# A change to a kernel

A Trainium2 kernel in Tile for eight cores. Each change is traced through the code before it is run; then its result is given, and at the end why.

## The inputs

From the reference program:

~~~python
D_MODEL = 1024
BATCH = 1
SEQ = 1024
DEPTH = 1
GRID_W = 64
CTX_LEN = 256
D_MIX = D_MODEL
D_ATTN = D_MIX // 2
D_CONV = D_MIX - D_ATTN
HEAD_DIM = 64
N_HEADS = D_ATTN // HEAD_DIM
WIN_H = 8
WIN_W = 16
CONV_K = 3
ROPE_THETA = 10000.0
RMS_EPS = 1e-6
SPLIT_POINTS = (D_ATTN, 2 * D_ATTN, 3 * D_ATTN, 4 * D_ATTN,
                4 * D_ATTN + D_CONV, 4 * D_ATTN + 2 * D_CONV, 4 * D_ATTN + 3 * D_CONV)
D_IN = 4 * D_ATTN + 4 * D_CONV
kernel_name = "hybrid_natten_shortconv_dit_block"
_drawn_inputs = setup_float32
def setup_float32(seed: int = 0) -> dict:
    key = jax.random.key(0)
    ks = jax.random.split(key, 14)
    f32 = jnp.float32
    x = jax.random.normal(ks[0], (BATCH, SEQ, D_MODEL), f32)
    c = jax.random.normal(ks[1], (BATCH, D_MODEL), f32)
    ctx = jax.random.normal(ks[2], (BATCH, CTX_LEN, D_MODEL), f32)
    c_ctx = jax.random.normal(ks[3], (D_MODEL,), f32)
    w_ada = jax.random.normal(ks[4], (DEPTH, D_MODEL, 3 * D_MODEL), f32) * (0.5 * D_MODEL ** -0.5)
    b_ada = jax.random.normal(ks[5], (DEPTH, 3 * D_MODEL), f32) * 0.01
    norm_g = 1.0 + 0.1 * jax.random.normal(ks[6], (DEPTH, D_MODEL), f32)
    w_in = jax.random.normal(ks[7], (DEPTH, D_MODEL, D_IN), f32) * D_MODEL ** -0.5
    q_norm_g = 1.0 + 0.1 * jax.random.normal(ks[8], (DEPTH, HEAD_DIM), f32)
    k_norm_g = 1.0 + 0.1 * jax.random.normal(ks[9], (DEPTH, HEAD_DIM), f32)
    rpb = 0.1 * jax.random.normal(ks[10], (DEPTH, N_HEADS, 2 * WIN_H - 1, 2 * WIN_W - 1), f32)
    conv_w = jax.random.normal(ks[11], (DEPTH, CONV_K, D_CONV), f32) * CONV_K ** -0.5
    conv_b = 0.01 * jax.random.normal(ks[12], (DEPTH, D_CONV), f32)
    w_out = jax.random.normal(ks[13], (DEPTH, D_MIX, D_MODEL), f32) * D_MIX ** -0.5
    return {"x": x, "c": c, "ctx": ctx, "c_ctx": c_ctx, "w_ada": w_ada, "b_ada": b_ada,
            "norm_g": norm_g, "w_in": w_in, "q_norm_g": q_norm_g, "k_norm_g": k_norm_g,
            "rpb": rpb, "conv_w": conv_w, "conv_b": conv_b, "w_out": w_out}
def setup_float32(seed=0):
    import zlib
    import numpy as np
    out = dict(_drawn_inputs(seed))
    spreads = {}
    factors = {'ctx': 6.223,
     'b_ada': 7.052,
     'q_norm_g': 8.0,
     'k_norm_g': 8.0,
     'rpb': 50.423,
     'conv_b': 36.693}
    for name, (base, spread) in spreads.items():
        noise = np.random.default_rng([zlib.crc32(name.encode()), seed]).standard_normal(out[name].shape)
        drawn = base * np.exp(spread * noise) if base else spread * noise
        out[name] = __import__('jax').numpy.asarray(drawn.astype(out[name].dtype))
    for name, factor in factors.items():
        out[name] = (out[name] * factor).astype(out[name].dtype)
    return out
def setup_inputs():
    return {k: jnp.asarray(v).astype(jnp.bfloat16) for k, v in setup_float32(0).items()}
~~~

## The kernel

This version passes the check below.

~~~python
import contextlib
import ml_dtypes
import numpy as np
import concourse.bass as bass
from concourse import mybir
AF = mybir.ActivationFunctionType
ALU = mybir.AluOpType
AX = mybir.AxisListType
BF = mybir.dt.bfloat16
F32 = mybir.dt.float32
ALL8 = ("core_a", "core_b", "hbm")
NEG = -1e30
PADR = 8
KC0 = (0, 8, 24, 40)
KW = (24, 31, 31, 24)
def input_shard_spec():
    return {
        "c": (None, ALL8),
        "ctx": (None, ALL8, None),
        "c_ctx": (ALL8,),
        "w_ada": (None, ALL8, None),
        "rpb": (None, ALL8, None, None),
        "conv_w": (None, None, ALL8),
        "conv_b": (None, ALL8),
        "w_out": (None, None, ALL8),
    }
def _constants():
    ident = np.eye(128)
    perm = np.zeros((128, 128))
    for m in range(128):
        if (m // 16) % 2 == 0:
            perm[m + 16, m] = -1.0
        else:
            perm[m - 16, m] = 1.0
    ones = np.zeros((128, 128))
    ones[:64, :64] = 1.0 / 64
    ones[64:, 64:] = 1.0 / 64
    cb = np.concatenate([ident, perm, ones, ident[::-1]], 1)
    inv = 10000.0 ** (-np.arange(16) / 16.0)
    tab = np.ones((128, 2, 80))
    for p in range(128):
        d = p % 64
        f = d % 16
        if d < 32:
            ang = np.arange(16) * inv[f]
            tab[p, 0, 0:16], tab[p, 1, 0:16] = np.cos(ang), np.sin(ang)
        else:
            ang = np.arange(64) * inv[f]
            tab[p, 0, 16:80], tab[p, 1, 16:80] = np.cos(ang), np.sin(ang)
    rows, cols = np.arange(16), np.arange(64)
    rs = np.clip(rows - 4, 0, 8)
    cs = np.clip(cols - 8, 0, 48)
    qh = np.zeros((48, 16, 64))
    kh = np.zeros((48, 16, 64))
    for i in rows:
        qh[i, i, :] = 1.0
        bad = (rows < rs[i]) | (rows >= rs[i] + 8)
        kh[i, bad, :] = NEG
    for j in cols:
        b, ci = j // 16, j % 16
        r = 16 + 16 * (b % 2) + ci
        qh[r, :, j] = 1.0
        win = np.arange(KC0[b], KC0[b] + KW[b])
        bad = win[(win < cs[j]) | (win >= cs[j] + 16)]
        kh[r][:, bad] = NEG
    qh = qh.reshape(48, 2, 8, 4, 16).transpose(0, 1, 3, 2, 4)
    hot = np.concatenate([qh.reshape(48, 1024), kh.reshape(48, 1024)], 1)
    b16 = ml_dtypes.bfloat16
    return cb.astype(b16), tab.reshape(128, 160).astype(np.float32), hot.astype(b16)
def kernel(tc, ins, outs):
    nc = tc.nc
    V, S, T, G = nc.vector, nc.scalar, nc.tensor, nc.gpsimd
    out = outs[0][0]
    x = ins["x"][0]
    cb_np, tab_np, hot_np = _constants()
    cb_d = nc.inline_tensor(cb_np, name="c_mats")
    tab_d = nc.inline_tensor(tab_np, name="c_rope")
    hot_d = nc.inline_tensor(hot_np, name="c_hot")
    pad_d = nc.dram_tensor("rpb_pad", [31 * 31], BF)
    with (
        tc.sbuf_pool(name="sb", bufs=1) as sb,
        tc.sbuf_pool(name="wk", bufs=2) as wk,
        tc.manual_schedule(),
    ):
        cT = sb.tile([128, 2], BF, name="cT")
        wa = sb.tile([128, 2048], BF, name="wa")
        wg = sb.tile([128, 1024], BF, name="wg")
        xs = sb.tile([128, 1024], BF, name="xs")
        cx = sb.tile([32, 1024], BF, name="cx")
        w = sb.tile([128, 8, 8, 64], BF, name="w")
        vr = sb.tile([32, 128], BF, name="vr")
        vq = sb.tile([6, 128], BF, name="vq")
        cb = sb.tile([128, 512], BF, name="cb")
        tab = sb.tile([128, 2, 80], F32, name="tab")
        qt = sb.tile([112, 8, 128], BF, name="qt")
        kt_ = sb.tile([112, 16, 64], BF, name="kt_")
        prow = sb.tile([1, 961], BF, name="prow")
        toep = sb.tile([128, 2, 2, 372], BF, name="toep")
        wo = sb.tile([128, 8, 128], BF, name="wo")
        xres = sb.tile([128, 2, 4, 128], BF, name="xres")
        ident, perm, onesm, flip = (cb[:, i * 128 : i * 128 + 128] for i in range(4))
        mall = sb.tile([128, 8, 32], F32, name="mall")
        gall = sb.tile([128, 8], F32, name="gall")
        xall = [sb.tile([128, 8, 8, 32], BF, name=f"xall{c}") for c in range(5)]
        mixall = [sb.tile([128, 8, 4, 128], BF, name=f"mixall{t}") for t in range(2)]
        fin = [sb.tile([128, 8, 128], BF, name=f"fin{t}") for t in range(8)]
        shared = [mall, gall, *xall, *mixall, *fin]
        DEP = mybir.DependencyInfo(mybir.DependencyClass.Sync, mybir.DependencyReason.DATA)
        def after(inst, target):
            tc.add_manual_dep(inst.ins, target.ins.name, DEP, reason="load order")
        eps = sb.tile([128, 1], F32, name="eps")
        warm = sb.tile([128, 1], F32, name="warm")
        V.memset(eps[:], 1e-6)
        V.memset(vq[:], 0.0)
        V.memset(prow[:], 0.0)
        S.dma_start(out=cT[:, 0:1], in_=ins["c"].rearrange("o k -> k o"))
        S.dma_start(out=cT[:, 1:2], in_=ins["c_ctx"].rearrange("(k o) -> k o", o=1))
        S.activation(warm[:], eps[:], AF.Exp)
        G.dma_start(out=wa[:, 0:1024], in_=ins["w_ada"][0][:, 0:1024])
        pid = nc.sync.partition_id()
        xsv = x.rearrange("(c r j) d -> r c j d", c=4, r=8)
        nc.sync.dma_start(out=xs[:], in_=xsv[bass.ds(pid, 1)].rearrange("o c j d -> (o c) j d"))
        nc.sync.dma_start(out=wa[:, 1024:2048], in_=ins["w_ada"][0][:, 1024:2048])
        S.dma_start(out=cb[:], in_=cb_d[:, :])
        G.dma_start(out=vr[0:24, :], in_=ins["b_ada"][0].rearrange("(t p) -> t p", p=128))
        G.dma_start(out=vr[24:32, :], in_=ins["norm_g"][0].rearrange("(t p) -> t p", p=128))
        G.dma_start(out=cx[:], in_=ins["ctx"][0])
        G.dma_start(out=vq[0:1, 0:64], in_=ins["q_norm_g"][:, :])
        G.dma_start(out=vq[0:1, 64:128], in_=ins["k_norm_g"][:, :])
        G.dma_start(out=vq[1:2, 0:64], in_=ins["k_norm_g"][:, :])
        G.dma_start(out=vq[2:5, 64:128], in_=ins["conv_w"][0])
        G.dma_start(out=vq[5:6, 0:64], in_=ins["conv_b"][:, :])
        wv = ins["w_in"][0].rearrange("(t p) (s r j) -> p t s r j", p=128, s=8, r=8)
        slot_of = (0, 1, 2, 3, 5, 4, 7, 6)
        def load_w(s):
            return nc.sync.dma_start(out=w[:, :, slot_of[s], :], in_=wv[:, :, s, bass.ds(pid, 1), :])
        for i in range(4):
            load_w(i)
        nc.sync.dma_start(out=tab[:].rearrange("p a b -> p (a b)"), in_=tab_d[:, :])
        with tc.collective(
            replica_groups=[list(range(8))],
            shared_outs=[t[:] for t in shared],
            sems=7 + 18,
        ) as cc:
            nsem = iter(cc.sems)
            def gather(dst, src, **kw):
                s = next(nsem)
                pat = kw or {"repeat": "R p f -> S p R f"}
                inc = cc.remote_dma_broadcast_einops(dst, src, remote_sem=s, **pat)
                cc.wait_inc(s, inc, acquire=[dst])
            p1 = contextlib.ExitStack()
            ps = p1.enter_context(tc.psum_pool(name="ps1", bufs=1))
            a0_, b0_, a1_, b1_ = (ps.tile([128, 512], F32, name=n) for n in ("a0", "b0", "a1", "b1"))
            mps = ps.tile([128, 512], F32, name="mps")
            e = sb.tile([128, 2], F32, name="e")
            S.activation(e[:], cT[:], AF.Exp, scale=-1.0)
            S.activation(warm[:], eps[:], AF.Abs_reciprocal_sqrt)
            V.tensor_scalar_add(e[:], e[:], 1.0)
            V.reciprocal(e[:], e[:])
            sc = sb.tile([128, 2], BF, name="sc")
            V.tensor_mul(sc[:], e[:], cT[:])
            vps = ps.tile([128, 64], BF, name="vps", tag="x1")
            T.transpose(vps[:, 0:32], vr[:], ident[0:32, 0:32])
            for t in range(16):
                T.matmul(mps[:, 2 * t : 2 * t + 2], wa[:, t * 128 : t * 128 + 128], sc[:], start=True, stop=True)
            ssq = sb.tile([128, 4], F32, name="ssq")
            junk = sb.tile([128, 512], BF, name="junk")
            junk2 = sb.tile([128, 1024], BF, name="junk2")
            S.activation(junk2[:, 0:512], xs[:, 0:512], AF.Square, accum_out=ssq[:, 0:1])
            V.scalar_tensor_tensor(
                junk[:], xs[:, 512:1024], 1.0, xs[:, 512:1024], op0=ALU.mult, op1=ALU.mult, accum_out=ssq[:, 1:2]
            )
            V.tensor_scalar(ssq[:, 2:3], ssq[:, 1:2], 1.0 / 1024, 1e-6, op0=ALU.mult, op1=ALU.add)
            rst = sb.tile([128, 2], F32, name="rst")
            S.activation(rst[:, 0:1], ssq[:, 0:1], AF.Abs_reciprocal_sqrt, bias=ssq[:, 2:3], scale=1.0 / 1024)
            S.activation(junk2[0:32, :], cx[:], AF.Square, accum_out=ssq[0:32, 3:4])
            S.activation(rst[0:32, 1:2], ssq[0:32, 3:4], AF.Abs_reciprocal_sqrt, bias=eps[0:32, :], scale=1.0 / 1024)
            vT = sb.tile([128, 64], F32, name="vT")
            V.tensor_copy(vT[:, 0:32], vps[:, 0:32])
            b8 = sb.tile([128, 24], F32, name="b8")
            V.tensor_scalar_mul(b8[:], vT[:, 0:24], 0.125)
            V.tensor_scalar_mul(xs[:], xs[:], rst[:, 0:1])
            xps = ps.tile([128, 8, 128], BF, name="xps", tag="x0")
            for k in range(8):
                T.transpose(xps[:, k, :], xs[:, k * 128 : k * 128 + 128], ident)
            wup = ps.tile([128, 512], F32, name="wup", tag="x2")
            for i in range(5):
                T.matmul(wup[:], ident, wa[:, 0:512], start=True, stop=True)
            msb = sb.tile([128, 16, 2], F32, name="msb")
            V.tensor_tensor(
                msb[:],
                mps[:, 0:32].rearrange("p (t o) -> p t o", o=2),
                b8[:, 0:16].unsqueeze(2).to_broadcast([128, 16, 2]),
                op=ALU.add,
            )
            gather(mall[:], msb[:].rearrange("p t o -> p (t o)"))
            xc = [sb.tile([128, 8, 32], BF, name=f"xc{c}") for c in range(5)]
            def send_x(c):
                gather(xall[c][:].rearrange("p r k j -> p r (k j)"), xc[c][:].rearrange("p k j -> p (k j)"))
            for c in range(4):
                V.tensor_copy(xc[c][:], xps[:, :, 32 * c : 32 * c + 32])
                send_x(c)
            V.tensor_scalar_mul(cx[:], cx[:], rst[0:32, 1:2])
            cps = ps.tile([128, 8, 32], BF, name="cps", tag="x2")
            for k in range(8):
                T.transpose(cps[:, k, :], cx[:, k * 128 : k * 128 + 128], ident[0:32, 0:32])
            T.transpose(vps[:, 32:38], vq[:], ident[0:6, 0:6])
            V.tensor_copy(xc[4][:], cps[:])
            send_x(4)
            msum = sb.tile([128, 16, 2], F32, name="msum")
            V.reduce_sum(msum[:].rearrange("p t o -> p (t o)"), mall[:].rearrange("p r f -> p f r"), axis=AX.X)
            aT = sb.tile([128, 8, 2], F32, name="aT")
            shT = sb.tile([128, 8, 2], BF, name="shT")
            V.scalar_tensor_tensor(
                aT[:], msum[:, 8:16, :], 1.0, vT[:, 24:32].unsqueeze(2).to_broadcast([128, 8, 2]),
                op0=ALU.add, op1=ALU.mult,
            )
            V.tensor_copy(shT[:], msum[:, 0:8, :])
            ws = sb.tile([128, 8, 512], BF, name="ws")
            wc = sb.tile([128, 8, 128], BF, name="wc")
            wf = w[:].rearrange("p k s j -> p k (s j)")
            def scale_w(k, lo, hi, eng):
                eng.tensor_scalar_mul(ws[:, k, lo:hi], wf[:, k, lo:hi], aT[:, k, 0:1])
            def scale_wc(k, eng):
                eng.tensor_scalar_mul(wc[:, k, :], wf[:, k, 64:192], aT[:, k, 1:2])
            bia = sb.tile([128, 5], F32, name="bia")
            hb = sb.tile([128, 5], F32, name="hb")
            def bias_mm(dst, m):
                cols = wf[:, :, 64:192] if m == 4 else wf[:, :, m * 128 : m * 128 + 128]
                for k in range(8):
                    T.matmul(dst, cols[:, k, :], shT[:, k, m // 4 : m // 4 + 1], start=(k == 0), stop=(k == 7))
            for k in range(8):
                scale_w(k, 0, 128, V)
            bias_mm(mps[:, 64:65], 0)
            bias_mm(mps[:, 65:66], 1)
            bias_mm(mps[:, 66:67], 4)
            for k in range(8):
                S.activation(ws[:, k, 128:256], wf[:, k, 128:256], AF.Copy, scale=aT[:, k, 0:1])
            V.tensor_copy(bia[:, 0:2], mps[:, 64:66])
            V.tensor_copy(bia[:, 4:5], mps[:, 66:67])
            V.tensor_copy(vT[:, 32:38], vps[:, 32:38])
            gg = sb.tile([128, 3], F32, name="gg")
            V.tensor_copy(gg[:, 0:1], vT[:, 32:33])
            V.tensor_scalar_mul(gg[0:64, 0:1], vT[0:64, 32:33], 0.125)
            V.scalar_tensor_tensor(gg[0:64, 1:2], vT[0:64, 32:33], 0.125, vT[0:64, 33:34], op0=ALU.mult, op1=ALU.mult)
            rope = []
            for a in range(2):
                r = sb.tile([128, 16, 64], BF, name=f"rope{a}")
                tg = sb.tile([128, 16], F32, name=f"tg{a}")
                V.tensor_scalar_mul(tg[:], tab[:, a, 0:16], gg[:, 0:1])
                rope.append((r[:].rearrange("p a b -> p (a b)"), tg))
            for h in range(2):
                for a in range(2):
                    r, tg = rope[a]
                    G.tensor_tensor(
                        r[:, h * 512 : h * 512 + 512].rearrange("p (c i j) -> p i c j", c=4, i=8),
                        tg[:, 8 * h : 8 * h + 8].unsqueeze(2).unsqueeze(3).to_broadcast([128, 8, 4, 16]),
                        tab[:, a, 16:80].rearrange("p (c j) -> p c j", c=4).unsqueeze(1).to_broadcast([128, 8, 4, 16]),
                        op=ALU.mult,
                    )
            rope = [r for r, _ in rope]
            def proj(acc, m, c, ks=range(8)):
                last = None
                for k in ks:
                    last = T.matmul(
                        acc.rearrange("p (r j) -> p r j", r=8),
                        ws[:, k, m * 128 : m * 128 + 128],
                        xall[c][:, :, k, :],
                        start=(k == 0), stop=(k == 7),
                    )
                return last
            qn = sb.tile([128, 1024], BF, name="qn")
            H = [slice(0, 512), slice(512, 1024)]
            sq = [sb.tile([128, 512], BF, name=f"sq{i}") for i in range(3)]
            raw = [sb.tile([128, 512], BF, name=f"raw{i}") for i in range(3)]
            rs = [sb.tile([128, 512], BF, name=f"rs{i}") for i in range(3)]
            ra = [sb.tile([128, 512], BF, name=f"ra{i}") for i in range(2)]
            rb_ = [sb.tile([128, 512], BF, name=f"rb{i}") for i in range(2)]
            nat = "p (i c j) -> p i c j"
            def norm1(i, acc, n, b, npart):
                S.activation(raw[i][:, 0:n], acc, AF.Identity, bias=bia[:, b : b + 1])
                V.tensor_mul(sq[i][0:npart, 0:n], raw[i][0:npart, 0:n], raw[i][0:npart, 0:n])
            def norm2(i, ms, n, npart):
                T.matmul(ms[0:npart], onesm[0:npart, 0:npart], sq[i][0:npart, 0:n], start=True, stop=True)
                S.activation(rs[i][0:npart, 0:n], ms[0:npart], AF.Abs_reciprocal_sqrt, bias=eps[0:npart, :])
            def rope1(h):
                V.tensor_mul(
                    qn[:, H[h]].rearrange("p (c i j) -> p i c j", c=4, i=8),
                    raw[h][:].rearrange(nat, i=8, c=4), rs[h][:].rearrange(nat, i=8, c=4),
                )
                V.tensor_mul(ra[h][:], qn[:, H[h]], rope[0][:, H[h]])
                V.tensor_mul(rb_[h][:], qn[:, H[h]], rope[1][:, H[h]])
            def rope2(h, rp):
                T.matmul(rp[:], ident, ra[h][:], start=True, stop=False)
                T.matmul(rp[:], perm, rb_[h][:], start=False, stop=True)
            def rope3(h, rp):
                S.copy(qt[0:64, 4 * h : 4 * h + 4, :].rearrange("p a b -> p (a b)"), rp[0:64, :])
                S.copy(
                    kt_[0:64, h * 8 : h * 8 + 8, :].rearrange("p i (c j) -> p c i j", c=4),
                    rp[64:128, :].rearrange("p (c i j) -> p c i j", c=4, i=8),
                )
            A = (a0_, a1_)
            B = (b0_, b1_)
            def pa(c):
                return proj(A[c // 2][:, 256 * (c % 2) : 256 * (c % 2) + 256], 0, c)
            def pb(c):
                return proj(B[c // 2][:, 256 * (c % 2) : 256 * (c % 2) + 256], 1, c)
            a0 = pa(0)
            after(load_w(4), a0)
            for i in range(5, 8):
                load_w(i)
            nc.sync.dma_start(out=qt[64:112, :, :].rearrange("p a b -> p (a b)"), in_=hot_d[:, 0:1024])
            nc.sync.dma_start(out=kt_[64:112, :, :].rearrange("p a b -> p (a b)"), in_=hot_d[:, 1024:2048])
            nc.sync.dma_start(out=prow[0:1, PADR * 31 : (PADR + 15) * 31], in_=ins["rpb"][0].rearrange("o a b -> o (a b)"))
            nc.sync.dma_start(out=pad_d.rearrange("(o f) -> o f", o=1), in_=prow[:])
            nc.sync.dma_start(out=wg[:], in_=ins["w_ada"][0][:, 2048:3072])
            for rb in range(2):
                for bi in range(2):
                    off = (PADR + (7, 3)[rb]) * 31 + (15, 7)[bi] - 7 * 31 - 15
                    src = bass.AP(tensor=pad_d, offset=off, ap=[[31, 8], [1, 16], [1, 372]])
                    nc.sync.dma_start(out=toep[:, rb, bi, :], in_=src)
            wov = ins["w_out"][0].rearrange("(h r p) n -> h p r n", h=2, p=64)
            nc.sync.dma_start(out=wo[64:128, :, :], in_=wov[0])
            nc.sync.dma_start(out=wo[0:64, :, :], in_=wov[1])
            xrv = x.rearrange("(b i c j) (r n) -> b i j c r n", b=2, i=8, c=4, r=8)
            for rb in range(2):
                for b in range(4):
                    nc.sync.dma_start(out=xres[:, rb, b, :], in_=xrv[rb, :, :, b, bass.ds(pid, 1), :].rearrange("i j o n -> i j (o n)"))
            pb(0)
            pa(1)
            norm1(0, A[0][:], 512, 0, 128)
            pb(1)
            ms0 = ps.tile([128, 512], F32, name="ms0", tag="x0")
            norm2(0, ms0, 512, 128)
            for k in range(8):
                scale_wc(k, V)
            pa(2)
            vz = sb.tile([128, 16, 64], BF, name="vz")
            vzf = vz[:].rearrange("p a b -> p (a b)")
            S.activation(vzf[:, H[0]], B[0][:], AF.Identity, bias=bia[:, 1:2])
            rope1(0)
            pa(3)
            rp0 = ps.tile([128, 512], F32, name="rp0", tag="x1")
            rope2(0, rp0)
            norm1(1, A[1][:], 512, 0, 128)
            rope3(0, rp0)
            pb(2)
            ms1 = ps.tile([128, 512], F32, name="ms1", tag="x0")
            norm2(1, ms1, 512, 128)
            rope1(1)
            pb(3)
            S.activation(vzf[:, H[1]], B[1][:], AF.Identity, bias=bia[:, 1:2])
            cacc = ps.tile([128, 512], F32, name="cacc", tag="x2")
            for k in range(8):
                T.matmul(
                    cacc[:, 0:256].rearrange("p (r j) -> p r j", r=8), wc[:, k, :], xall[4][:, :, k, :],
                    start=(k == 0), stop=(k == 7),
                )
            rp1 = ps.tile([128, 512], F32, name="rp1", tag="x1")
            rope2(1, rp1)
            rope3(1, rp1)
            norm1(2, cacc[:, 0:256], 256, 4, 64)
            vcT = raw[2]
            for k in range(8):
                scale_w(k, 256, 512, V)
            vwin = []
            for b in range(4):
                n = 4 * KW[b]
                t_ = sb.tile([64, 16 * 31], BF, name=f"vwin{b}")
                G.tensor_copy(
                    t_[:, 0 : 4 * n].rearrange("p (a b) -> p a b", a=16),
                    vz[0:64, :, KC0[b] : KC0[b] + KW[b]],
                )
                vwin.append(t_)
            vw = []
            vc = sb.tile([128, 128], BF, name="vc")
            def vwindows():
                vtp = ps.tile([128, 4, 256], BF, name="vtp", tag="pt")
                vcp = ps.tile([128, 128], BF, name="vcp", tag="o")
                for b in range(4):
                    n = 4 * KW[b]
                    for g in range(4):
                        T.transpose(vtp[0:n, b, g * 64 : g * 64 + 64], vwin[b][:, g * n : g * n + n], ident[0:64, 0:64])
                for g in range(2):
                    T.transpose(vcp[:, g * 64 : g * 64 + 64], vcT[64:128, g * 128 : g * 128 + 128], ident[64:128, 64:128])
                t_ = sb.tile([128, 4, 256], BF, name="vw")
                V.tensor_copy(t_[0:124, 1:3, :], vtp[0:124, 1:3, :])
                V.tensor_copy(t_[0:96, 0:4:3, :], vtp[0:96, 0:4:3, :])
                vw.extend(t_[:, b, :] for b in range(4))
                V.tensor_copy(vc[:], vcp[:])
            c1 = [sb.tile([128, 512], BF, name=f"c1{h}") for h in range(2)]
            d1 = [sb.tile([128, 512], BF, name=f"d1{h}") for h in range(2)]
            th = sb.tile([128, 1024], BF, name="th")
            tz = sb.tile([64, 1024], BF, name="tz")
            sz = sb.tile([128, 16, 64], BF, name="sz")
            szf = sz[:].rearrange("p a b -> p (a b)")
            wz = sb.tile([64, 1024], BF, name="wz")
            mix = sb.tile([128, 2, 4, 128], BF, name="mix")
            yb = [sb.tile([64, 512], BF, name=f"yb{h}") for h in range(2)]
            td = sb.tile([128, 1026], BF, name="td")
            hcb = sb.tile([128, 1], F32, name="hcb")
            dw = sb.tile([128, 3, 64], BF, name="dw")
            accs, ys = {}, {}
            def conv_prep():
                V.tensor_scalar_mul(hcb[0:64, :], vT[0:64, 37:38], 0.5)
                for i in range(3):
                    V.tensor_scalar(dw[64:128, i, :], ident[64:128, 64:128], vT[64:128, 34 + i : 35 + i], 0.5, op0=ALU.mult, op1=ALU.mult)
                V.memset(td[:, 0:1], 0.0)
                V.memset(td[:, 1025:1026], 0.0)
            def cd(m, h, q):
                if q == 0:
                    accs[m, h] = ps.tile([128, 512], F32, name=f"acc{m}{h}", tag=f"c{h}")
                c = q // 2
                proj(accs[m, h][:, 256 * c : 256 * c + 256], m, 2 * h + c, range(4 * (q % 2), 4 * (q % 2) + 4))
            def ev_c(h):
                S.activation(c1[h][:], accs[2, h][:], AF.Identity, bias=bia[:, 2:3])
            def ev_d(h):
                S.activation(d1[h][:], accs[3, h][:], AF.Identity, bias=bia[:, 3:4])
                S.activation(tz[:, H[h]], accs[3, h][0:64, :], AF.Tanh, bias=hb[0:64, 3:4], scale=0.5)
            def conv_mul(h):
                V.tensor_mul(td[:, 1 + h * 512 : 513 + h * 512], c1[h][:], d1[h][:])
                V.scalar_tensor_tensor(wz[:, H[h]], tz[:, H[h]], 1.0, td[0:64, 1 + h * 512 : 513 + h * 512], op0=ALU.add, op1=ALU.mult)
            def conv1(h):
                y = ps.tile([128, 512], F32, name=f"y{h}", tag=f"c{h}")
                for i in range(3):
                    T.matmul(y[0:64, :], dw[64:128, i, :], td[64:128, i + h * 512 : i + h * 512 + 512], start=(i == 0), stop=(i == 2))
                ys[h] = y
            def ev_y(h):
                S.activation(yb[h][:], ys[h][0:64, :], AF.Identity, bias=hcb[0:64, :])
            def conv2(h):
                V.tensor_mul(
                    mix[0:64, h].rearrange("p c (i j) -> p i c j", i=8),
                    yb[h][:].rearrange("p (i c j) -> p i c j", i=8, c=4),
                    wz[:, H[h]].rearrange("p (i c j) -> p i c j", i=8, c=4),
                )
                gather(mixall[h][0:64].rearrange("p r c n -> p r (c n)"), mix[0:64, h].rearrange("p c n -> p (c n)"))
            def silu_za(h):
                S.activation(th[64:128, H[h]], vzf[64:128, H[h]], AF.Tanh, scale=0.5)
                V.scalar_tensor_tensor(szf[64:128, H[h]], th[64:128, H[h]], 1.0, vzf[64:128, H[h]], op0=ALU.add, op1=ALU.mult)
            gsb = sb.tile([128, 8], F32, name="gsb")
            gcol = sb.tile([128, 1], F32, name="gcol")
            gid = sb.tile([128, 128], F32, name="gid")
            onef = sb.tile([128, 128], F32, name="onef")
            gbc = sb.tile([128, 128], BF, name="gbc")
            def gate1():
                gp = ps.tile([128, 512], F32, name="gp", tag="o")
                for t in range(8):
                    T.matmul(gp[:, t : t + 1], wg[:, t * 128 : t * 128 + 128], sc[:, 0:1], start=True, stop=True)
                V.tensor_add(gsb[:], gp[:, 0:8], b8[:, 16:24])
                gather(gall[:], gsb[:], rearrange="R p S -> S p R")
                V.memset(onef[:], 1.0)
            def gate2():
                gps = ps.tile([128, 512], F32, name="gps", tag="c0")
                V.reduce_sum(gcol[:], gall[:], axis=AX.X)
                V.tensor_scalar_mul(gid[:], ident, gcol[:])
                T.matmul(gps[:, 0:128], onef[:], gid[:], start=True, stop=True)
                V.tensor_copy(gbc[:], gps[:, 0:128])
                G.tensor_tensor(wo[:], wo[:], gbc[:].unsqueeze(1).to_broadcast([128, 8, 128]), op=ALU.mult)
            zero = sb.tile([128, 640], BF, name="zero")
            pes, pTs, ls, nms, sps = {}, {}, {}, {}, {}
            late = {}
            def geo(t):
                rb, b = t // 4, t % 4
                return rb, b, KW[b], 12 * KW[b]
            def score(t):
                rb, b, W, L = geo(t)
                sp = ps.tile([128, 1024], F32, name=f"sp{t}", tag=f"s{t % 2}")
                sps[t] = sp
                lat = sp[:, 512 - L : 512].rearrange("p (a b) -> p a b", a=12)
                T.matmul(lat, qt[:, t, :], kt_[:, 4 * rb : 4 * rb + 12, KC0[b] : KC0[b] + W], start=True, stop=False)
                tp = toep[:, rb, 0 if b == 0 else 1, :].rearrange("p (a b) -> p a b", a=12)[:, :, 0:W]
                T.matmul(lat, flip, tp, start=False, stop=True)
                T.matmul(sp[:, 512:768], qn[0:64, t * 128 : t * 128 + 128], kc[:], start=True, stop=True)
            def rowmax(t):
                _, _, _, L = geo(t)
                nms[t] = wk.tile([128, 1], F32, name="nm")
                V.reduce_max(nms[t][:], sps[t][:, 512 - L : 768], axis=AX.X, negate=True)
            def expo(t):
                _, _, _, L = geo(t)
                pes[t] = wk.tile([128, 640], BF, name="pe")
                ls[t] = wk.tile([128, 1], F32, name="l")
                S.activation(pes[t][:, 0 : L + 256], sps[t][:, 512 - L : 768], AF.Exp, bias=nms[t][:], accum_out=ls[t][:])
            def normalise(t):
                _, _, _, L = geo(t)
                V.reciprocal(ls[t][:], ls[t][:])
                V.tensor_scalar_mul(pes[t][:, 0 : L + 256], pes[t][:, 0 : L + 256], ls[t][:])
            def flipP(t):
                _, _, W, L = geo(t)
                lo, co = 0, L
                pt = late["pt"]
                for j in range(3):
                    T.transpose(pt[0 : 4 * W, j, :], pes[t][:, lo + 4 * W * j : lo + 4 * W * j + 4 * W], ident)
                for j in range(2):
                    T.transpose(pt[:, 3 + j, :], pes[t][:, co + 128 * j : co + 128 * j + 128], ident)
            def evacP(t):
                pTs[t] = wk.tile([128, 5, 128], BF, name="pT")
                S.copy(pTs[t][:], late["pt"][:])
            def value(t):
                rb, b, W, L = geo(t)
                late["o"] = ps.tile([128, 512], F32, name=f"ot{t}", tag="o")
                ot = late["o"][64:128, 0:128]
                for j in range(3):
                    g = rb + j
                    T.matmul(ot, vw[b][0 : 4 * W, g * 64 : g * 64 + 64], pTs[t][0 : 4 * W, j, :], start=(j == 0), stop=False)
                for j in range(2):
                    T.matmul(ot, vc[:, j * 64 : j * 64 + 64], pTs[t][:, 3 + j, :], start=False, stop=(j == 1))
            def mixing(t):
                rb, b, _, _ = geo(t)
                V.scalar_tensor_tensor(
                    mix[64:128, rb, b, :].rearrange("p (i j) -> p i j", i=8),
                    late["o"][64:128, 0:128].rearrange("p (i j) -> p i j", i=8),
                    0.5, sz[64:128, 8 * rb : 8 * rb + 8, 16 * b : 16 * b + 16], op0=ALU.mult, op1=ALU.mult,
                )
                gather(mixall[rb][64:128, :, b, :], mix[64:128, rb, b, :])
            def outproj(t):
                rb, b, _, _ = geo(t)
                late["p"] = ps.tile([128, 512], F32, name=f"op{t}", tag=f"c{t % 2}")
                for r in range(8):
                    T.matmul(late["p"][:, 0:128], mixall[rb][:, r, b, :], wo[:, r, :], start=(r == 0), stop=(r == 7))
            def final(t):
                rb, b, _, _ = geo(t)
                ob = sb.tile([128, 128], BF, name=f"ob{t}")
                V.tensor_add(ob[:], late["p"][:, 0:128], xres[:, rb, b, :])
                gather(fin[t][:], ob[:])
                nc.sync.dma_start(
                    out=out.rearrange("(b i c j) d -> b c i j d", b=2, i=8, c=4)[rb, b],
                    in_=fin[t][:].rearrange("p r n -> p (r n)"),
                )
            msc = ps.tile([128, 512], F32, name="msc", tag="x0")
            norm2(2, msc[:, 0:256], 256, 64)
            kc = sb.tile([64, 256], BF, name="kc")
            V.scalar_tensor_tensor(kc[:], raw[2][0:64, 0:256], gg[0:64, 1:2], rs[2][0:64, 0:256], op0=ALU.mult, op1=ALU.mult)
            p1.close()
            ps = p1.enter_context(tc.psum_pool(name="ps2", bufs=1))
            V.memset(zero[:], 0.0)
            bcd = ps.tile([128, 512], F32, name="bcd", tag="c1")
            bias_mm(bcd[:, 0:1], 2)
            bias_mm(bcd[:, 1:2], 3)
            V.tensor_copy(bia[:, 2:4], bcd[:, 0:2])
            V.tensor_scalar_mul(hb[:, 2:4], bia[:, 2:4], 0.5)
            conv_prep()
            for q in range(4):
                cd(2, 0, q)
            score(0)
            rowmax(0)
            ev_c(0)
            silu_za(0)
            cd(2, 1, 0)
            cd(2, 1, 1)
            score(1)
            expo(0)
            silu_za(1)
            vwindows()
            late["pt"] = ps.tile([128, 5, 128], BF, name="pt", tag="pt")
            V.tensor_copy(late["pt"][:].rearrange("p a b -> p (a b)"), zero[:])
            cd(2, 1, 2)
            cd(2, 1, 3)
            fill = {
                0: [lambda q=q: cd(3, 0, q) for q in range(4)] + [lambda: ev_c(1)],
                1: [lambda q=q: cd(3, 1, q) for q in range(4)] + [lambda: ev_d(0), lambda: conv_mul(0)],
                2: [gate1, lambda: ev_d(1), lambda: conv_mul(1)],
                3: [lambda: conv1(0), lambda: conv1(1)],
                4: [lambda: ev_y(0), lambda: ev_y(1), lambda: conv2(0), lambda: conv2(1), gate2],
            }
            outs_at = {6: (0,), 7: (1, 2), 8: (3, 4), 9: (5, 6), 10: (7,)}
            for i in range(11):
                if i + 1 < 8:
                    rowmax(i + 1)
                if i < 8:
                    normalise(i)
                if i + 2 < 8:
                    score(i + 2)
                if i + 1 < 8:
                    expo(i + 1)
                if 0 <= i - 1 < 8:
                    value(i - 1)
                    mixing(i - 1)
                if i < 8:
                    flipP(i)
                    evacP(i)
                for f in fill.get(i, ()):
                    f()
                for t in outs_at.get(i, ()):
                    outproj(t)
                    final(t)
            p1.close()
~~~

## The check

Each version is built for the chip and then run in the instruction-level simulator with its race detector on. The run must end, and the outputs must be finite and agree with the reference within bounds. A version can fail by a data race, a semaphore race, a deadlock, NaN or inf, wrong values, a read of memory that it has not written, or a refusal by the build. The simulator fills memory that was never written with NaN and refuses most reads of bytes that still belong to an earlier tile. Tile gives a tile its slot at its first write; tiles of one tag take their slots in the order in which the code first writes them, while other ready work may be reordered; a deadlock over slots is found when the kernel is built.

## Change 1, to the kernel above

~~~diff
--- before.py
+++ after.py
@@ -108,35 +108,6 @@
         DEP = mybir.DependencyInfo(mybir.DependencyClass.Sync, mybir.DependencyReason.DATA)
         def after(inst, target):
             tc.add_manual_dep(inst.ins, target.ins.name, DEP, reason="load order")
-        eps = sb.tile([128, 1], F32, name="eps")
-        warm = sb.tile([128, 1], F32, name="warm")
-        V.memset(eps[:], 1e-6)
-        V.memset(vq[:], 0.0)
-        V.memset(prow[:], 0.0)
-        S.dma_start(out=cT[:, 0:1], in_=ins["c"].rearrange("o k -> k o"))
-        S.dma_start(out=cT[:, 1:2], in_=ins["c_ctx"].rearrange("(k o) -> k o", o=1))
-        S.activation(warm[:], eps[:], AF.Exp)
-        G.dma_start(out=wa[:, 0:1024], in_=ins["w_ada"][0][:, 0:1024])
-        pid = nc.sync.partition_id()
-        xsv = x.rearrange("(c r j) d -> r c j d", c=4, r=8)
-        nc.sync.dma_start(out=xs[:], in_=xsv[bass.ds(pid, 1)].rearrange("o c j d -> (o c) j d"))
-        nc.sync.dma_start(out=wa[:, 1024:2048], in_=ins["w_ada"][0][:, 1024:2048])
-        S.dma_start(out=cb[:], in_=cb_d[:, :])
-        G.dma_start(out=vr[0:24, :], in_=ins["b_ada"][0].rearrange("(t p) -> t p", p=128))
-        G.dma_start(out=vr[24:32, :], in_=ins["norm_g"][0].rearrange("(t p) -> t p", p=128))
-        G.dma_start(out=cx[:], in_=ins["ctx"][0])
-        G.dma_start(out=vq[0:1, 0:64], in_=ins["q_norm_g"][:, :])
-        G.dma_start(out=vq[0:1, 64:128], in_=ins["k_norm_g"][:, :])
-        G.dma_start(out=vq[1:2, 0:64], in_=ins["k_norm_g"][:, :])
-        G.dma_start(out=vq[2:5, 64:128], in_=ins["conv_w"][0])
-        G.dma_start(out=vq[5:6, 0:64], in_=ins["conv_b"][:, :])
-        wv = ins["w_in"][0].rearrange("(t p) (s r j) -> p t s r j", p=128, s=8, r=8)
-        slot_of = (0, 1, 2, 3, 5, 4, 7, 6)
-        def load_w(s):
-            return nc.sync.dma_start(out=w[:, :, slot_of[s], :], in_=wv[:, :, s, bass.ds(pid, 1), :])
-        for i in range(4):
-            load_w(i)
-        nc.sync.dma_start(out=tab[:].rearrange("p a b -> p (a b)"), in_=tab_d[:, :])
         with tc.collective(
             replica_groups=[list(range(8))],
             shared_outs=[t[:] for t in shared],
@@ -148,6 +119,37 @@
                 pat = kw or {"repeat": "R p f -> S p R f"}
                 inc = cc.remote_dma_broadcast_einops(dst, src, remote_sem=s, **pat)
                 cc.wait_inc(s, inc, acquire=[dst])
+            eps = sb.tile([128, 1], F32, name="eps")
+            warm = sb.tile([128, 1], F32, name="warm")
+            V.memset(eps[:], 1e-6)
+            V.memset(vq[:], 0.0)
+            V.memset(prow[:], 0.0)
+            S.dma_start(out=cT[:, 0:1], in_=ins["c"].rearrange("o k -> k o"))
+            S.dma_start(out=cT[:, 1:2], in_=ins["c_ctx"].rearrange("(k o) -> k o", o=1))
+            S.dma_start(out=wa[:, 0:1024], in_=ins["w_ada"][0][:, 0:1024])
+            S.activation(warm[:], eps[:], AF.Exp)
+            pid = nc.sync.partition_id()
+            xsv = x.rearrange("(c r j) d -> r c j d", c=4, r=8)
+            nc.sync.dma_start(out=xs[:], in_=xsv[bass.ds(pid, 1)].rearrange("o c j d -> (o c) j d"))
+            nc.sync.dma_start(out=cb[:], in_=cb_d[:, :])
+            nc.sync.dma_start(out=wa[:, 1024:2048], in_=ins["w_ada"][0][:, 1024:2048])
+            G.dma_start(out=vr[0:24, :], in_=ins["b_ada"][0].rearrange("(t p) -> t p", p=128))
+            G.dma_start(out=vr[24:32, :], in_=ins["norm_g"][0].rearrange("(t p) -> t p", p=128))
+            G.dma_start(out=vq[0:1, 0:64], in_=ins["q_norm_g"][:, :])
+            G.dma_start(out=vq[0:1, 64:128], in_=ins["k_norm_g"][:, :])
+            G.dma_start(out=vq[1:2, 0:64], in_=ins["k_norm_g"][:, :])
+            G.dma_start(out=vq[2:5, 64:128], in_=ins["conv_w"][0])
+            G.dma_start(out=vq[5:6, 0:64], in_=ins["conv_b"][:, :])
+            G.dma_start(out=cx[:], in_=ins["ctx"][0])
+            wv = ins["w_in"][0].rearrange("(t p) (s r j) -> p t s r j", p=128, s=8, r=8)
+            slot_of = (0, 1, 2, 3, 5, 4, 7, 6)
+            def load_w(s):
+                return nc.sync.dma_start(out=w[:, :, slot_of[s], :], in_=wv[:, :, s, bass.ds(pid, 1), :])
+            nc.sync.dma_start(out=prow[0:1, PADR * 31 : (PADR + 15) * 31], in_=ins["rpb"][0].rearrange("o a b -> o (a b)"))
+            for i in range(4):
+                load_w(i)
+            nc.sync.dma_start(out=pad_d.rearrange("(o f) -> o f", o=1), in_=prow[:])
+            nc.sync.dma_start(out=tab[:].rearrange("p a b -> p (a b)"), in_=tab_d[:, :])
             p1 = contextlib.ExitStack()
             ps = p1.enter_context(tc.psum_pool(name="ps1", bufs=1))
             a0_, b0_, a1_, b1_ = (ps.tile([128, 512], F32, name=n) for n in ("a0", "b0", "a1", "b1"))
@@ -183,9 +185,10 @@
             xps = ps.tile([128, 8, 128], BF, name="xps", tag="x0")
             for k in range(8):
                 T.transpose(xps[:, k, :], xs[:, k * 128 : k * 128 + 128], ident)
-            wup = ps.tile([128, 512], F32, name="wup", tag="x2")
-            for i in range(5):
-                T.matmul(wup[:], ident, wa[:, 0:512], start=True, stop=True)
+            def warmup(n):
+                for _ in range(n):
+                    T.matmul(a1_[:], ident, wa[:, 0:512], start=True, stop=True)
+            warmup(3)
             msb = sb.tile([128, 16, 2], F32, name="msb")
             V.tensor_tensor(
                 msb[:],
@@ -200,13 +203,6 @@
             for c in range(4):
                 V.tensor_copy(xc[c][:], xps[:, :, 32 * c : 32 * c + 32])
                 send_x(c)
-            V.tensor_scalar_mul(cx[:], cx[:], rst[0:32, 1:2])
-            cps = ps.tile([128, 8, 32], BF, name="cps", tag="x2")
-            for k in range(8):
-                T.transpose(cps[:, k, :], cx[:, k * 128 : k * 128 + 128], ident[0:32, 0:32])
-            T.transpose(vps[:, 32:38], vq[:], ident[0:6, 0:6])
-            V.tensor_copy(xc[4][:], cps[:])
-            send_x(4)
             msum = sb.tile([128, 16, 2], F32, name="msum")
             V.reduce_sum(msum[:].rearrange("p t o -> p (t o)"), mall[:].rearrange("p r f -> p f r"), axis=AX.X)
             aT = sb.tile([128, 8, 2], F32, name="aT")
@@ -231,6 +227,7 @@
                     T.matmul(dst, cols[:, k, :], shT[:, k, m // 4 : m // 4 + 1], start=(k == 0), stop=(k == 7))
             for k in range(8):
                 scale_w(k, 0, 128, V)
+            warmup(2)
             bias_mm(mps[:, 64:65], 0)
             bias_mm(mps[:, 65:66], 1)
             bias_mm(mps[:, 66:67], 4)
@@ -238,6 +235,11 @@
                 S.activation(ws[:, k, 128:256], wf[:, k, 128:256], AF.Copy, scale=aT[:, k, 0:1])
             V.tensor_copy(bia[:, 0:2], mps[:, 64:66])
             V.tensor_copy(bia[:, 4:5], mps[:, 66:67])
+            V.tensor_scalar_mul(cx[:], cx[:], rst[0:32, 1:2])
+            cps = ps.tile([128, 8, 32], BF, name="cps", tag="x2")
+            for k in range(8):
+                T.transpose(cps[:, k, :], cx[:, k * 128 : k * 128 + 128], ident[0:32, 0:32])
+            T.transpose(vps[:, 32:38], vq[:], ident[0:6, 0:6])
             V.tensor_copy(vT[:, 32:38], vps[:, 32:38])
             gg = sb.tile([128, 3], F32, name="gg")
             V.tensor_copy(gg[:, 0:1], vT[:, 32:33])
@@ -249,6 +251,7 @@
                 tg = sb.tile([128, 16], F32, name=f"tg{a}")
                 V.tensor_scalar_mul(tg[:], tab[:, a, 0:16], gg[:, 0:1])
                 rope.append((r[:].rearrange("p a b -> p (a b)"), tg))
+            ev4 = V.tensor_copy(xc[4][:], cps[:])
             for h in range(2):
                 for a in range(2):
                     r, tg = rope[a]
@@ -258,6 +261,8 @@
                         tab[:, a, 16:80].rearrange("p (c j) -> p c j", c=4).unsqueeze(1).to_broadcast([128, 8, 4, 16]),
                         op=ALU.mult,
                     )
+                if h == 0:
+                    send_x(4)
             rope = [r for r, _ in rope]
             def proj(acc, m, c, ks=range(8)):
                 last = None
@@ -305,20 +310,20 @@
                 return proj(A[c // 2][:, 256 * (c % 2) : 256 * (c % 2) + 256], 0, c)
             def pb(c):
                 return proj(B[c // 2][:, 256 * (c % 2) : 256 * (c % 2) + 256], 1, c)
+            warmup(3)
             a0 = pa(0)
             after(load_w(4), a0)
-            for i in range(5, 8):
-                load_w(i)
+            load_w(5)
+            after(load_w(6), ev4)
+            load_w(7)
             nc.sync.dma_start(out=qt[64:112, :, :].rearrange("p a b -> p (a b)"), in_=hot_d[:, 0:1024])
             nc.sync.dma_start(out=kt_[64:112, :, :].rearrange("p a b -> p (a b)"), in_=hot_d[:, 1024:2048])
-            nc.sync.dma_start(out=prow[0:1, PADR * 31 : (PADR + 15) * 31], in_=ins["rpb"][0].rearrange("o a b -> o (a b)"))
-            nc.sync.dma_start(out=pad_d.rearrange("(o f) -> o f", o=1), in_=prow[:])
-            nc.sync.dma_start(out=wg[:], in_=ins["w_ada"][0][:, 2048:3072])
             for rb in range(2):
                 for bi in range(2):
                     off = (PADR + (7, 3)[rb]) * 31 + (15, 7)[bi] - 7 * 31 - 15
                     src = bass.AP(tensor=pad_d, offset=off, ap=[[31, 8], [1, 16], [1, 372]])
                     nc.sync.dma_start(out=toep[:, rb, bi, :], in_=src)
+            nc.sync.dma_start(out=wg[:], in_=ins["w_ada"][0][:, 2048:3072])
             wov = ins["w_out"][0].rearrange("(h r p) n -> h p r n", h=2, p=64)
             nc.sync.dma_start(out=wo[64:128, :, :], in_=wov[0])
             nc.sync.dma_start(out=wo[0:64, :, :], in_=wov[1])
@@ -330,25 +335,25 @@
             pa(1)
             norm1(0, A[0][:], 512, 0, 128)
             pb(1)
+            pa(2)
             ms0 = ps.tile([128, 512], F32, name="ms0", tag="x0")
             norm2(0, ms0, 512, 128)
             for k in range(8):
                 scale_wc(k, V)
-            pa(2)
             vz = sb.tile([128, 16, 64], BF, name="vz")
             vzf = vz[:].rearrange("p a b -> p (a b)")
             S.activation(vzf[:, H[0]], B[0][:], AF.Identity, bias=bia[:, 1:2])
             rope1(0)
             pa(3)
+            norm1(1, A[1][:], 512, 0, 128)
+            pb(2)
             rp0 = ps.tile([128, 512], F32, name="rp0", tag="x1")
             rope2(0, rp0)
-            norm1(1, A[1][:], 512, 0, 128)
             rope3(0, rp0)
-            pb(2)
             ms1 = ps.tile([128, 512], F32, name="ms1", tag="x0")
             norm2(1, ms1, 512, 128)
+            pb(3)
             rope1(1)
-            pb(3)
             S.activation(vzf[:, H[1]], B[1][:], AF.Identity, bias=bia[:, 1:2])
             cacc = ps.tile([128, 512], F32, name="cacc", tag="x2")
             for k in range(8):
@@ -356,10 +361,10 @@
                     cacc[:, 0:256].rearrange("p (r j) -> p r j", r=8), wc[:, k, :], xall[4][:, :, k, :],
                     start=(k == 0), stop=(k == 7),
                 )
+            norm1(2, cacc[:, 0:256], 256, 4, 64)
             rp1 = ps.tile([128, 512], F32, name="rp1", tag="x1")
             rope2(1, rp1)
             rope3(1, rp1)
-            norm1(2, cacc[:, 0:256], 256, 4, 64)
             vcT = raw[2]
             for k in range(8):
                 scale_w(k, 256, 512, V)
@@ -408,7 +413,7 @@
                 V.memset(td[:, 0:1], 0.0)
                 V.memset(td[:, 1025:1026], 0.0)
             def cd(m, h, q):
-                if q == 0:
+                if q == 0 and (m, h) not in accs:
                     accs[m, h] = ps.tile([128, 512], F32, name=f"acc{m}{h}", tag=f"c{h}")
                 c = q // 2
                 proj(accs[m, h][:, 256 * c : 256 * c + 256], m, 2 * h + c, range(4 * (q % 2), 4 * (q % 2) + 4))
@@ -526,44 +531,61 @@
                     out=out.rearrange("(b i c j) d -> b c i j d", b=2, i=8, c=4)[rb, b],
                     in_=fin[t][:].rearrange("p r n -> p (r n)"),
                 )
-            msc = ps.tile([128, 512], F32, name="msc", tag="x0")
+            p1.close()
+            ps = p1.enter_context(tc.psum_pool(name="ps2", bufs=1))
+            for h in range(2):
+                accs[2, h] = ps.tile([128, 512], F32, name=f"acc2{h}", tag=f"c{h}")
+            msc = ps.tile([128, 512], F32, name="msc", tag="pt")
+            bcd = ps.tile([128, 512], F32, name="bcd", tag="o")
             norm2(2, msc[:, 0:256], 256, 64)
+            cd(2, 0, 0)
+            cd(2, 0, 1)
             kc = sb.tile([64, 256], BF, name="kc")
             V.scalar_tensor_tensor(kc[:], raw[2][0:64, 0:256], gg[0:64, 1:2], rs[2][0:64, 0:256], op0=ALU.mult, op1=ALU.mult)
-            p1.close()
-            ps = p1.enter_context(tc.psum_pool(name="ps2", bufs=1))
-            V.memset(zero[:], 0.0)
-            bcd = ps.tile([128, 512], F32, name="bcd", tag="c1")
             bias_mm(bcd[:, 0:1], 2)
             bias_mm(bcd[:, 1:2], 3)
             V.tensor_copy(bia[:, 2:4], bcd[:, 0:2])
             V.tensor_scalar_mul(hb[:, 2:4], bia[:, 2:4], 0.5)
-            conv_prep()
-            for q in range(4):
-                cd(2, 0, q)
             score(0)
             rowmax(0)
-            ev_c(0)
-            silu_za(0)
-            cd(2, 1, 0)
-            cd(2, 1, 1)
+            V.memset(zero[:], 0.0)
+            conv_prep()
+            cd(2, 0, 2)
+            cd(2, 0, 3)
             score(1)
             expo(0)
-            silu_za(1)
             vwindows()
             late["pt"] = ps.tile([128, 5, 128], BF, name="pt", tag="pt")
             V.tensor_copy(late["pt"][:].rearrange("p a b -> p (a b)"), zero[:])
-            cd(2, 1, 2)
-            cd(2, 1, 3)
-            fill = {
-                0: [lambda q=q: cd(3, 0, q) for q in range(4)] + [lambda: ev_c(1)],
-                1: [lambda q=q: cd(3, 1, q) for q in range(4)] + [lambda: ev_d(0), lambda: conv_mul(0)],
-                2: [gate1, lambda: ev_d(1), lambda: conv_mul(1)],
-                3: [lambda: conv1(0), lambda: conv1(1)],
-                4: [lambda: ev_y(0), lambda: ev_y(1), lambda: conv2(0), lambda: conv2(1), gate2],
+            silu_za(0)
+            ev_c(0)
+            cd(2, 1, 0)
+            cd(2, 1, 1)
+            silu_za(1)
+            CD = lambda m, h, q: lambda: cd(m, h, q)
+            fill1 = {0: [CD(2, 1, 2)], 1: [CD(3, 0, 1)], 2: [CD(3, 1, 1)], 3: [gate1], 8: [lambda: op(3)], 9: [lambda: op(5)]}
+            fill2 = {0: [CD(2, 1, 3)], 1: [CD(3, 0, 2)], 2: [CD(3, 1, 2)], 5: [gate2], 7: [lambda: op(1)]}
+            fill3 = {
+                0: [CD(3, 0, 0)],
+                1: [CD(3, 0, 3), CD(3, 1, 0)],
+                2: [CD(3, 1, 3)],
+                4: [lambda: conv1(0), lambda: conv1(1)],
+                6: [lambda: op(0)],
+                7: [lambda: op(2)],
+                8: [lambda: op(4)],
+                9: [lambda: op(6), lambda: op(7)],
             }
-            outs_at = {6: (0,), 7: (1, 2), 8: (3, 4), 9: (5, 6), 10: (7,)}
-            for i in range(11):
+            late_ev = {
+                1: [lambda: ev_c(1)],
+                2: [lambda: ev_d(0), lambda: ev_d(1)],
+                3: [lambda: conv_mul(0), lambda: conv_mul(1)],
+                4: [lambda: ev_y(0), lambda: ev_y(1)],
+                5: [lambda: conv2(0), lambda: conv2(1)],
+            }
+            def op(t):
+                outproj(t)
+                final(t)
+            for i in range(10):
                 if i + 1 < 8:
                     rowmax(i + 1)
                 if i < 8:
@@ -572,15 +594,18 @@
                     score(i + 2)
                 if i + 1 < 8:
                     expo(i + 1)
+                for f in fill1.get(i, ()):
+                    f()
                 if 0 <= i - 1 < 8:
                     value(i - 1)
                     mixing(i - 1)
+                for f in fill2.get(i, ()):
+                    f()
                 if i < 8:
                     flipP(i)
                     evacP(i)
-                for f in fill.get(i, ()):
+                for f in fill3.get(i, ()):
                     f()
-                for t in outs_at.get(i, ()):
-                    outproj(t)
-                    final(t)
+                for f in late_ev.get(i, ()):
+                    f()
             p1.close()
~~~

### Trace

1. The diff, in order.
 - Prologue (`eps` to `tab`): now inside `tc.collective`. `wa[:, 0:1024]` moves from G to S, `cb` from S to sync, and the `prow` and `pad_d` loads move up on sync.
 - `wup` (tag x2) becomes `warmup(n)`, writing `a1_`; it is called with 3, 2 and 3.
 - The `cx`/`cps` (x2)/`vps[:, 32:38]` work moves behind `bias_mm`. `ev4` is named, and `send_x(4)` sits after the first half of the rope loop.
 - `load_w(6)` waits on `ev4`; `wg` moves behind `toep`.
 - `pa`/`pb`/`norm`/`rope` are interleaved differently in ps1.
 - `p1.close()` moves above `norm2(2, ...)`. `msc` takes tag pt and `bcd` tag o in ps2, and `accs[2, h]` are made early.
 - `fill` and `outs_at` become `fill1`, `fill2`, `fill3` and `late_ev`, with 10 loop trips.

2. Prologue. Does anything read before its load? `warm` reads `eps` after its memset. `vq` and `prow` are cleared by V before the loads that fill parts of them. `vr` rows 0:24 and 24:32 are both loaded. `pid` is taken before `xs` and `load_w` use it. `prow` reaches `pad_d` after `prow` is filled; `toep` reads `pad_d` later on the same queue. The Trainium skill's DMA page says a queue does not order two DMAs, so that dependency needs a semaphore. Both the write and the `toep` reads name `pad_d`, and the framework generates the waits. Moving the write earlier adds no access and reverses no pair.

3. `warmup`. It writes all 512 columns of `a1_`, one bank, with `start=True`, from `ident` and `wa[:, 0:512]`, both already loaded by name. The first reader of `a1_` is `norm1(1, A[1][:], ...)`. `pa(2)` writes columns 0:256 and `pa(3)` columns 256:512 before it, each with `start=(k == 0)`. The last `warmup(3)` precedes `pa(0)`, so no warm-up lands between `pa(2)` and that read. A warm-up value cannot survive.

4. Accumulation bits. Does `start=True` of `pa(3)` break `pa(2)`? The Trainium skill's PSUM page says the first-matmul flag clears bits, not data, over the whole bank. `pa(2)` has run k=0..7 by then, so its sums stand. In `bias_mm`, each column of `mps` finishes its eight matmuls before the next begins. Likewise `cd(2, 0, 0)` and `cd(2, 0, 1)` close half 0 before `cd(2, 0, 2)` opens half 1, though other banks' matmuls come between.

5. `cps` and `vps`. x2 now holds `cps`, read by `ev4`, then `cacc`. x1 holds `vps`, whose columns 32:38 are read by `V.tensor_copy(vT[:, 32:38], ...)` before `gg`, then `rp0`, then `rp1`. x0 holds `xps`, `ms0`, `ms1`. Each earlier tile has its last reader in the code before the next tile's first write. `cx` is scaled after `rst[0:32, 1:2]` is made. The transposes write 32 or 6 columns, even counts at even offsets.

6. Waits on loads. Can `load_w(6)` wait for something that waits for it? `ev4` needs `cps`, and V ahead of it needs `tab`, `aT` and w slots 0..3; these are issued on sync before `load_w(4)`. `load_w(4)` waits for `a0`, which needs `ws` columns 0:128 and `xall[0]`. Slots 4..7 are read first by `scale_w(k, 256, 512, V)` and by `bias_mm(bcd...)`, both later than `ev4`. There is no cycle.

7. Semaphores. `nsem` hands out mall 1, x 5, gall 1, conv2 2, mixing 8, final 8: 25 = 7 + 18. All cores run one program, so the order agrees across cores. `send_x(4)` is still sixth. `xall[4]` is read only by the `cacc` matmuls, after the gather with `acquire=[dst]`.

8. Reordered ps1 work. `norm1(1)` follows `pa(3)`; `pb(2)` writes `B[1]`, a different bank. `rope2(0)` follows `rope1(0)`, and `norm2(1)` follows `norm1(1)`. `rope1(1)` follows `norm2(1)`, since `rs[1]` is written there. `norm1(2)` reads `cacc` and `bia[:, 4:5]`, both made. `scale_wc` is still ahead of `cacc`.

9. ps2 space. c0, c1, pt and o take one bank each; s0 and s1 are `[128, 1024]` F32 = 4 KiB, two banks each. 4 + 4 = 8 banks, the whole PSUM. ps1 has a0, b0, a1, b1, mps, x0, x1, x2 = 8. After `p1.close()` no ps1 tile is named: `norm2(2)` reads `sq[2]` and writes `msc`; `kc` reads `raw[2]`, `gg` and `rs[2]`, all in SBUF.

10. Tags pt and o. pt: `msc`, read into `rs[2]`, then `vtp`, read by V, then `late["pt"]`, zeroed from `zero` after its memset. o: `bcd`, read into `bia`, then `vcp`, `ot0` (i=1), `ot1` (i=2), `gp` (i=3, fill1), `ot2` (i=3). `gp` is copied out by `gsb` before `value(2)`.

11. Tags c0 and c1 by hand. c0: `acc20`, read by `ev_c(0)` before the loop; `acc30` from i=0; `ev_d(0)` i=2; `y0` i=4, `ev_y(0)` i=4; `gps` i=5; op0 i=6; op2 i=7; op4 i=8; op6 i=9. c1: `acc21` finishes with `CD(2, 1, 2)` and `CD(2, 1, 3)` at i=0, but `ev_c(1)` stands in `late_ev[1]`. `CD(3, 1, 0)` is in `fill3[1]`, ahead of that read.

12. Is that a deadlock? `acc31` gets its slot at its first matmul, which must wait until `ev_c(1)` releases `acc21`. `ev_c(1)` is on ScalarE and needs `acc21` and `bia`, both produced earlier. Ahead of it on ScalarE are `expo(2)` and `evacP(1)`. These need `score(2)`, `rowmax(2)` and `flipP(1)`, all written before `CD(3, 1, 0)`, as are the V steps `normalise(1)` and `mixing(0)`. Nothing needed sits behind the blocked matmul on TensorE. Since ready work may pass a matmul waiting for a slot, `ev_c(1)` runs, the slot frees, and `CD(3, 1, 0)` goes on. The cost is a stall. It would bite only if the build insisted on placing instructions across engines in strict code order, which the stated slot rule does not say.

13. `acc31`: quarter 0 at i=1, then 1, 2, 3 at i=2 in fill1, fill2, fill3; `ev_d(1)` follows in `late_ev[2]`. `acc30`: quarter 0 at i=0, then 1, 2, 3 at i=1. The guard `(m, h) not in accs` still makes (3, h) at q=0. `conv_mul` at i=3 has `c1`, `d1` and `tz`. `conv1` at i=4 reads `td` up to column 513 for h=0, which `conv_mul(1)` wrote at i=3; the border columns come from `conv_prep`. `conv2` is at i=5 after `ev_y`.

14. Outputs. `gate1` i=3, `gate2` i=5, before op(0) at i=6, so `wo` is scaled first. op1 is at i=7 fill2, op3 at i=8 fill1, op5 at i=9 fill1; op6 and op7 at i=9 fill3. `mixing(7)` happens at i=8, before op7. All eight tiles 0..7 appear once, so ten trips suffice. `op` is defined before the loop calls its lambdas.

15. Loop buffers. `score(i+2)` reuses s(i%2) after `expo(i)` of the trip before. `pe`, `nm` and `pT` have two slots, and `pe` t is used up by `flipP(t)` before `expo(t+2)` in trip t+1. `silu_za` fills `sz` before `mixing(0)` at i=1.

16. Weighing. No unordered access, missing write, wrong index or bank overflow was found. The riskiest new access is the first write of `acc31` at `CD(3, 1, 0)` before its predecessor's reader in code order; `1: [lambda: ev_c(1)]`, independent of anything behind that matmul, closes it. The forecast is a pass, with a build deadlock on that slot as the residual risk.

Verdict before the run: it passes the check (chance of passing: 80 in 100).

### Result

The version passed the check.

## Why change 1 passed

A near version read memory that it had not written, or went out of bounds:

~~~text
concourse.bass_interp.WorkerFailure: Worker process crashed during simulation: 1 (exit code 1), 2 (exit code 1), 3 (exit code 1), 4 (exit code 1), 5 (exit code 1), 6 (exit code 1), 7 (exit code 1), 8 (exit code 1)
Worker 1 raised RuntimeError: Attempt to read data for sbuf tensor td_507 (id: 98) accessed memory that's partially uninitialized
(The other workers' errors are in this exception's `raised`, and on stderr.)
~~~

From that version to this one (the hunks that bear on the fault; 5 others are left out):

~~~diff
--- before.py
+++ after.py
@@ -561,5 +564,5 @@
             silu_za(1)
             CD = lambda m, h, q: lambda: cd(m, h, q)
-            fill1 = {0: [CD(2, 1, 2)], 1: [CD(3, 0, 1)], 2: [CD(3, 1, 1)], 3: [gate1], 4: [lambda: conv1(1)], 8: [lambda: op(3)], 9: [lambda: op(5)]}
+            fill1 = {0: [CD(2, 1, 2)], 1: [CD(3, 0, 1)], 2: [CD(3, 1, 1)], 3: [gate1], 8: [lambda: op(3)], 9: [lambda: op(5)]}
             fill2 = {0: [CD(2, 1, 3)], 1: [CD(3, 0, 2)], 2: [CD(3, 1, 2)], 5: [gate2], 7: [lambda: op(1)]}
             fill3 = {
@@ -567,5 +570,5 @@
                 1: [CD(3, 0, 3), CD(3, 1, 0)],
                 2: [CD(3, 1, 3)],
-                3: [lambda: conv1(0)],
+                4: [lambda: conv1(0), lambda: conv1(1)],
                 6: [lambda: op(0)],
                 7: [lambda: op(2)],
@@ -575,8 +578,8 @@
             late_ev = {
                 1: [lambda: ev_c(1)],
-                2: [lambda: ev_d(0)],
-                3: [lambda: conv_mul(0), lambda: ev_d(1)],
-                4: [lambda: conv_mul(1), lambda: ev_y(0)],
-                5: [lambda: ev_y(1), lambda: conv2(0), lambda: conv2(1)],
+                2: [lambda: ev_d(0), lambda: ev_d(1)],
+                3: [lambda: conv_mul(0), lambda: conv_mul(1)],
+                4: [lambda: ev_y(0), lambda: ev_y(1)],
+                5: [lambda: conv2(0), lambda: conv2(1)],
             }
             def op(t):
~~~

The easiest place to break was `td`. `conv1(h)` reads `td[64:128, i + h * 512 : i + h * 512 + 512]` for i = 0, 1, 2: columns 0 to 513 for h=0 and 512 to 1025 for h=1. `conv_mul(0)` writes columns 1 to 512, `conv_mul(1)` writes 513 to 1024, and `conv_prep` clears columns 0 and 1025. Each half therefore needs both `conv_mul` calls first. The lines `3: [lambda: conv_mul(0), lambda: conv_mul(1)]` in `late_ev` and `4: [lambda: conv1(0), lambda: conv1(1)]` in `fill3` place both writes a trip ahead of both reads.

In the near version `conv1(0)` stood at `3:` in `fill3`, and the loop runs `fill3` before `late_ev`, where `conv_mul(0)` stood in the same trip. It likewise put `conv1(1)` at `4:` in `fill1`, before `conv_mul(1)` in `late_ev`. The message names `td_507` as partially uninitialized: only the two border columns had been written. The likely failing read is `conv1(0)`'s first matmul, which comes first in the code. The deciding rule follows from the code and the message: a read written ahead of its producer has no write to wait for.

On a chip. No chip run of this version is shown, and a pass in the simulator leaves that open.

The trace in hindsight. The forecast was right. Step 13 decided it: it placed both `conv_mul` calls at i=3, `conv1` at i=4, and noticed that h=0 reaches column 513, written by `conv_mul(1)`. No step's conclusion is false; step 6 loosely counts `aT` among what is issued on sync, whereas V computes it from `msum` and `vT`, which leaves its finding of no cycle intact. Recounted: 25 semaphores, 8 banks in each PSUM pool, eight output tiles in ten trips. Step 12 rested on how the build treats a first write that stands before the earlier tile's last reader; the pass settles that `CD(3, 1, 0)` ahead of `ev_c(1)` does not deadlock. Step 16 ranked that slot as riskiest, while the near run failed at the `td` order, which step 13 had already closed.

To carry over. When a loop's work is redistributed over per-trip lists, lay the lists out in the order the trip runs them and check that every column a windowed read touches, including the one past its half, is written in an earlier place.
